# A change to a kernel

A Trainium2 kernel in raw Bass. Each change is traced through the code before it is run; then its result is given, and at the end why.

## The inputs

From the reference program:

~~~python
D_MODEL = 1024
BATCH = 1
SEQ = 512
DEPTH = 1
FOURIER_GROUPS = 4
FOURIER_WIDTH = D_MODEL // 2
FOURIER_GROUP_DIM = FOURIER_WIDTH // FOURIER_GROUPS
MLA_HEADS = 8
QK_NOPE_DIM = 64
QK_ROPE_DIM = 32
V_HEAD_DIM = (D_MODEL // 2) // MLA_HEADS
Q_LORA_RANK = 384
KV_LORA_RANK = 256
Q_BLOCK = 128
ROPE_THETA = 10000.0
D_FF = 2816
NORM_EPS = 1e-6
N_ADA = 9
W_IN_COLS = FOURIER_WIDTH + Q_LORA_RANK + KV_LORA_RANK + QK_ROPE_DIM + 2 * D_MODEL
SPLIT_1 = FOURIER_WIDTH
SPLIT_2 = SPLIT_1 + Q_LORA_RANK
SPLIT_3 = SPLIT_2 + KV_LORA_RANK
SPLIT_4 = SPLIT_3 + QK_ROPE_DIM
HEAD_DIM = 64
NSA_HEADS = 8
NSA_KV = 2
DSA_HEADS = 8
IDX_HEADS = 4
IDX_DIM = 64
CMP_LEN = 32
CMP_STRIDE = 16
CMP_HIDDEN = 2 * HEAD_DIM
SLC_LEN = 64
SLC_TOPN = 16
WIN = 512
DSA_TOPK = 256
D_FF_2 = 4 * D_MODEL
D_MIX = (NSA_HEADS + DSA_HEADS) * HEAD_DIM
EPS = 1e-6
SLC_Q_BLOCK = 16
NEG = -1e30
NSA_COLS = [NSA_HEADS * HEAD_DIM] + [NSA_KV * HEAD_DIM] * 6 + [NSA_HEADS * 3]
D_IN = sum(IN_COLS)
def setup_inputs(seed=0):
    out = dict(first_inputs(seed))
    for name, value in second_inputs(seed + 1).items():
        if name != "x":
            out[name + "_2"] = value
    return out
def setup_inputs(seed=0):
    import zlib
    import numpy as np
    out = dict(_drawn_inputs(seed))
    spreads = {}
    factors = {'ada_b': 4.127,
     'ffn1_norm': 8.0,
     'mix_norm': 8.0,
     'q_norm': 8.0,
     'w_q_up': 8.0,
     'kv_norm': 8.0,
     'w_kv_up': 4.817,
     'w_mla_out': 4.517,
     'ffn2_norm': 8.0,
     'b_ada_2': 3.469,
     'g_pre_mix_2': 4.467,
     'g_post_mix_2': 8.0,
     'g_pre_ffn_2': 8.0,
     'g_post_ffn_2': 8.0,
     'cmp_pe_k_2': 8.0,
     'cmp_pe_v_2': 56.514,
     'cmp_w1_k_2': 3.105,
     'cmp_w2_k_2': 3.165}
    for name, (base, spread) in spreads.items():
        noise = np.random.default_rng([zlib.crc32(name.encode()), seed]).standard_normal(out[name].shape)
        drawn = base * np.exp(spread * noise) if base else spread * noise
        out[name] = __import__('jax').numpy.asarray(drawn.astype(out[name].dtype))
    for name, factor in factors.items():
        out[name] = (out[name] * factor).astype(out[name].dtype)
    return out
~~~

## The kernel

This version passes the check below. Parts that the changes do not touch are left out, as marked.

~~~python
from contextlib import ExitStack
import numpy as np
import concourse.bass as bass
from concourse import mybir
F32 = mybir.dt.float32
F32R = mybir.dt.float32r
I32 = mybir.dt.int32
ALU = mybir.AluOpType
ACT = mybir.ActivationFunctionType
AX = mybir.AxisListType.X
P = 128
D = 1024
T = 512
NC = D // P
# ... lines 15 to 20 left out
NSA_HEADS, NSA_KV, HD = 8, 2, 64
IDX_HEADS = 4
CMP_LEN, CMP_STRIDE = 32, 16
N_CMP = (T - CMP_LEN) // CMP_STRIDE + 1
TOPK = min(256, T // 4)
NEG = -1e30
TAKEN = -3e38
# ... lines 28 to 35 left out
I2 = dict(qn=0, kc=512, vc=640, ks=768, vs=896, kw=1024, vw=1152, gl=1280, qd=1304, kd=1816, vd=1880,
# ... lines 37 to 51 left out
W_CMP = W_IN2 + 11
W_OUT2 = W_CMP + 4
# ... lines 54 to 65 left out
def constants():
# ... lines 67 to 76 left out
    k[:, K_CAUSAL:K_CAUSAL + T] = np.where(np.arange(T)[None, :] <= p + T - P, 0, NEG)
    for qc in range(NQ):
        n = np.arange(32)[None, :]
        seen = (n * CMP_STRIDE + CMP_LEN - 1 <= qc * P + p) & (n < N_CMP)
        k[:, K_CADD + 32 * qc:K_CADD + 32 * qc + 32] = np.where(seen, 0, NEG)
# ... lines 82 to 92 left out
def build(nc, a, out, debug=None):
# ... lines 94 to 96 left out
    def place(name, shape, dt=F32, at=None):
        n = 4 * int(np.prod(shape[1:]))
        if at is None:
            at = used[0]
            used[0] += -(-n // 32) * 32
        return nc.alloc_sbuf_tensor_at(name, shape, dt, offset=at)
    def sem(name):
        return ctx.enter_context(nc.semaphore(name))
# ... lines 105 to 108 left out
    h_hi = place("h_hi", [P, NC, T], F32R)
    h_lo = place("h_lo", [P, NC, T], F32R)
# ... lines 111 to 121 left out
    tt = place("tt", [P, 2, T])
# ... lines 123 to 126 left out
    def at(kb):
        assert arena + kb * KB <= end, kb
        return int(arena + kb * KB)
# ... lines 130 to 159 left out
    qn = place("qn", [P, 4, T], at=at(0))
    ks = place("ks", [P, 2, T], at=at(8))
    kw = place("kw", [P, 2, T], at=at(12))
    qd = place("qd", [P, 4, T], at=at(16))
    kd = place("kd", [P, T], at=at(24))
    v2 = place("v2", [P, NQ, 320], at=at(26))
    score = place("score", [P, 1152], at=at(31))
# ... lines 167 to 174 stand in the diff
    vcmp = place("vcmp", [P, 2, 64], at=at(63))
    w2sb = place("w2sb", [P, 3, 64], at=at(63.5))
# ... lines 177 to 182 stand in the diff
    kc = place("kc", [P, T + CMP_STRIDE], at=at(76))
    vc = place("vc", [P, T + CMP_STRIDE], at=at(78.25))
    qi = place("qi", [P, 2, T], at=at(80.5))
    ki = place("ki", [P, T], at=at(84.5))
    relu = place("relu", [P, 2, T], at=at(86.5))
    small2 = place("small2", [P, 64], at=at(90.5))
    y2 = place("y2", [P, NC, T], at=at(64))
# ... lines 190 to 194 left out
    ps = ctx.enter_context(nc.psum_tensor("ps", [P, 8, 512], F32))
    B_ADA, B_NORM, B_NORM2 = 4, 5, 6
    raw_in = [sem("raw_in0"), sem("raw_in1")]
    hi_done = sem("hi_done")
    split_done = sem("split_done")
    tile_used = sem("tile_used")
    x_in, kst_in, vec_in, pos_in, w2_in = sem("x_in"), sem("kst_in"), sem("vec_in"), sem("pos_in"), sem("w2_in")
    set_up = sem("set_up")
    x_tr, vec_tr, vec_ready, c_ready = sem("x_tr"), sem("vec_tr"), sem("vec_ready"), sem("c_ready")
    ada_in = [sem("ada_in0"), sem("ada_in1")]
    ada_summed, ada_mm, mod_read, fac_ready = sem("ada_summed"), sem("ada_mm"), sem("mod_read"), sem("fac_ready")
    dve_step, act_step, pool_step = sem("dve_step"), sem("act_step"), sem("pool_step")
    x_ready, y_ready = sem("x_ready"), sem("y_ready")
    n_sq, n_acc, n_sum, n_std, n_rb = (sem(f"norm_{s}") for s in ("sq", "acc", "sum", "std", "rb"))
    l_sq, l_acc, l_sum, l_std, l_rb = (sem(f"lat_{s}") for s in ("sq", "acc", "sum", "std", "rb"))
    h_t, h_hi_done, h_lo_done = sem("h_t"), sem("h_hi_done"), sem("h_lo_done")
    l_t, l_hi_done, l_lo_done = sem("l_t"), sem("l_hi_done"), sem("l_lo_done")
    ffn = [{s: sem(f"ffn{i}_{s}") for s in ("gu", "silu", "hid", "down")} for i in (1, 2)]
    f3 = {s: sem(f"ffn3_{s}") for s in ("up", "relu", "sq", "hid", "down")}
    win_mm, win_hi, win_free = sem("win_mm"), sem("win_hi"), sem("win_free")
    ang, tab_ready, sin_done = sem("ang"), sem("tab_ready"), sem("sin_done")
    rp_mm, rp_raw, rp_rot, rp_out = sem("rp_mm"), sem("rp_raw"), sem("rp_rot"), sem("rp_out")
    kv_mm, kv_ev, kr_copied = sem("kv_mm"), sem("kv_ev"), sem("kr_copied")
    at_s, at_nm, at_exp, at_p, at_tr, at_ev, at_pv = (sem(f"at_{s}") for s in ("s", "nm", "exp", "p", "tr", "ev", "pv"))
    o_hi_done, o_lo_done = sem("o_hi_done"), sem("o_lo_done")
    gate_mm, gate_done, yb_mm, yb_read, yb_sum, yb_hi, yb_lo = (
        sem(s) for s in ("gate_mm", "gate_done", "yb_mm", "yb_read", "yb_sum", "yb_hi", "yb_lo"))
    wo_mm = sem("wo_mm")
# ... lines 223 to 228 stand in the diff
    wo2_mm = sem("wo2_mm")
    ident = kst[:, K_ID:K_ID + P]
    block = ctx.enter_context(nc.Block())
    def w2d(w):
        return w.rearrange("o (k p) m -> p (o k) m", p=P)
    def tile_plan():
        t = {}
# ... lines 236 to 260 left out
        t[W_IN2 + 1] = parts(("kd", HD), ("kd", HD), ("ki", HD), ("ki", HD))
# ... lines 262 to 266 left out
        for j, name in enumerate(("ks", "kw")):
            t[W_IN2 + 7 + j] = parts(*(((name, HD * g), HD) for g in (0, 0, 1, 1)))
        t[W_IN2 + 9] = whole(w_in2[:, :, I2["qd"]:I2["qd"] + 256])
        t[W_IN2 + 10] = whole(w_in2[:, :, I2["qd"] + 256:I2["qd"] + 512])
        for j, name in enumerate(("cmp_w1_k_2", "cmp_w1_v_2")):
            src = a[name].rearrange("o (l d) j -> d (o l) j", d=HD)
            for u in range(2):
                part = src[:, 16 * u:16 * u + 16, :]
                t[W_CMP + 2 * j + u] = [(part, 0, P, 0), (part, 0, P, HD)], 16, P
# ... lines 276 to 293 left out
    def signal(ins, s, i, per, tiles=1):
        ins.then_inc(tile_used, tiles) if i % per == per - 1 else ins.then_inc(s, 1)
    def wait_product(eng, s, i, per, n0, tiles=1, before=0):
        if i % per == per - 1:
            eng.wait_ge(tile_used, n0 + (i // per + 1) * tiles)
# ... lines 299 to 302 left out
    def wait_rot2(eng, i):
        if ROT2[i][1]:
            eng.wait_ge(tile_used, ROT2[i][0] + 1)
        else:
            eng.wait_ge(rp_mm, 6 + sum(1 - last for _, last in ROT2[:i + 1]))
    @block.sync
    def _(sp):
# ... lines 310 to 334 left out
        for i in range(2):
# ... lines 336 to 365 left out
            else:
                for n in range(W_IN2, W_FFN3):
                    load_tile(n)
                    if n == W_CMP:
# ... lines 370 to 389 left out
    def _(pool):
        def split(n, kc, cols, i=0, per=0, first=False, rows=P):
            size = kc * cols
            src, hi, lo = (t[0:rows, n % 2, 0:size] for t in (raw, w_hi, w_lo))
            pool.wait_ge(raw_in[n % 2], i * (8 * per) + arrived[n])
            if not first:
                pool.wait_ge(tile_used, i * per + (n - 1))
            pool.tensor_tensor(hi[:, 0:8], src[:, 0:8], ones[:, 0:8], ALU.mult)
            hi_rest, src_rest = hi[:, 8:size], src[:, 8:size]
            pool.tensor_scalar(hi_rest, src_rest, 1.0, 1.0, ALU.mult, ALU.mult).then_inc(hi_done, 1)
            pool.wait_ge(hi_done, i * per + (n + 1))
            pool.tensor_tensor(lo, src, hi.bitcast(F32), ALU.subtract).then_inc(split_done, 1)
# ... lines 402 to 428 left out
    def half_of(t, h, c=None):
        r = HD * (h % 2)
        return t[r:r + HD] if c is None else t[r:r + HD, c]
    def causal_mask(qc):
        return kst[:, K_CAUSAL + T - P * (qc + 1):K_CAUSAL + T]
    SCORE_AT = [None, 0, 256, 640]
    def dsa_mask(qc):
        return causal_mask(0) if qc == 0 else score[:, SCORE_AT[qc]:SCORE_AT[qc] + P * (qc + 1)]
    def block2_units():
        units = []
        for h in range(NSA_HEADS):
            g = h // (NSA_HEADS // NSA_KV)
            for b, k in enumerate((ks, kw)):
                units.append(dict(
                    q=(lambda h, qc: half_of(qn, h, h // 2)[:, P * qc:P * qc + P]),
                    k=(lambda h, n, k=k, g=g: half_of(k, h, g)[:, 0:n]), h=h,
                    width=lambda qc: P * (qc + 1), mask=causal_mask, scale=HD ** -0.5,
                    gate=(lambda qc, h=h, b=b: gsig[:, qc, 3 * h + 1 + b:3 * h + 2 + b]),
                    v=(lambda h, c, b=b, g=g: v2[:, c, P * b + HD * g:P * b + HD * g + HD]), causal=True,
                    first=b == 0, last=b == 1, cmp=g if b == 0 else None))
        for h in range(8):
            units.append(dict(
                q=(lambda h, qc: half_of(qd, h, h // 2)[:, P * qc:P * qc + P]),
                k=(lambda h, n: half_of(kd, h)[:, 0:n]), h=h,
                width=lambda qc: P * (qc + 1), mask=dsa_mask, scale=HD ** -0.5, gate=None,
                v=(lambda h, c: v2[:, c, 256:320]), causal=True, first=True, last=True, cmp=None))
        return units
    ATT = [dict(units=mla_units(), t0=0, u0=0, c0=0, pt=pt1, p=p1, small=small1),
# ... lines 457 to 461 left out
    def _(pe):
        def mm3(o, wh, wl, xh, xl, start, stop):
            pe.matmul(o, wh, xh, start=start, stop=False)
            pe.matmul(o, wh, xl, start=False, stop=False)
            return pe.matmul(o, wl, xh, start=False, stop=stop)
        def group(o, n, kc, cols, c0, m, xh, xl, k0=0, start=True, stop=True):
            wh, wl = slot(w_hi, n, kc, cols), slot(w_lo, n, kc, cols)
            for k in range(kc):
                last = mm3(o, wh[:, k, c0:c0 + m], wl[:, k, c0:c0 + m], xh[:, k0 + k], xl[:, k0 + k],
# ... lines 471 to 502 left out
        def run_ffn(i):
# ... lines 504 to 506 left out
            for half, (n0, it0, iters) in enumerate(halves):
# ... lines 508 to 512 left out
                with pe.Fori(0, iters) as it:
                    for u in range(2):
# ... lines 515 to 520 left out
                        last.then_inc(tile_used, 1)
# ... lines 522 to 527 left out
                with pe.Fori(0, 2) as jj:
                    for jo in range(2):
                        pe.wait_ge(x_ready, jj * 4 + (x0 + 2 * jo - 2))
                        for u in range(2):
# ... lines 532 to 536 left out
                            last.then_inc(tile_used, 1)
# ... lines 538 to 548 left out
        for j, outs in enumerate((((0, P), (P, P)), ((0, P), (P, P)), ((0, P), (64, QK)), ((0, P), (P, P)), ((0, P), (P, P)))):
            n = W_MIX + j
            pe.wait_ge(split_done, n + 1)
            for c0, m in outs:
                last = win_group(g, n, NC, plan[n][2], c0, m, h_hi, h_lo)
# ... lines 554 to 561 left out
        for gr in range(4):
            for sp2 in range(2):
                pe.wait_ge(win_free, g - 3)
                if sp2 == 0:
                    pe.wait_ge(win_free, 7 + gr)
                for c in range(2):
                    s = slice(P * (2 * sp2 + c), P * (2 * sp2 + c) + P)
                    last = mm3(ps[:, g % 4, 256 * c:256 * c + 256], u_hi[:, gr, s], u_lo[:, gr, s], ch, cl, True, True)
# ... lines 570 to 572 left out
        for gr in range(4):
            pe.wait_ge(win_free, max(g - 3, 18))
            for j in range(2):
                th, tl = slot(w_hi, W_DFT_S + j, 4, T), slot(w_lo, W_DFT_S + j, 4, T)
                for c in range(NQ):
                    lo = (a_lo_0, a_lo_1)[c // 2][:, c % 2, gr, P * j:P * j + P]
                    last = mm3(ps[:, g % 4], a_hi[:, c, gr, P * j:P * j + P], lo, th[:, c], tl[:, c],
                               j == 0 and c == 0, j == 1 and c == NQ - 1)
            signal(last, win_mm, gr, 4, tiles=2)
# ... lines 582 to 591 left out
        def rot(r, lhs, rows, src):
            pe.wait_ge(rp_raw, r + 1)
            if r >= 2:
                pe.wait_ge(rp_out, r - 1)
            pe.matmul(ps[0:rows, 2 + r % 2], lhs, src[0:rows, r % 2], start=True, stop=True).then_inc(rp_rot, 1)
# ... lines 597 to 615 left out
        for c in range(NQ):
            i = MLA_HEADS + c
            pe.wait_ge(kv_ev, i - 2)
            for k in range(2):
                s = slice(P * c, P * c + P)
                last = mm3(ps[:, 5 + i % 3], ln_hi[:, 3 + k, s], ln_lo[:, 3 + k, s],
                           vh[:, k, :, NOPE:P], vl[:, k, :, NOPE:P], k == 0, k == 1)
            signal(last, kv_mm, i, MLA_HEADS + NQ)
        def attention(att):
            units, t0, u0, pt = att["units"], att["t0"], att["u0"], att["pt"]
# ... lines 626 to 634 left out
            def transposes(t):
# ... lines 636 to 639 left out
                for c in range(x["width"](qc) // P):
                    last = pe.transpose(ps[:, B_T[t % 2], P * c:P * c + P],
                                        att["p"][:, t % 3, P * c:P * c + P], ident)
                last.then_inc(at_tr, 1)
            def values(u):
                x = units[u]
                h = x["h"]
                r = HD * (h % 2)
                pair = pairs_done(units, u - 1) if u else 0
                o = ps[r:r + HD, B_O[pair % 2]]
                pe.wait_ge(at_ev, t0 + 4 * u + 4)
                if x["first"] and h % 2 == 0 and pair >= 2:
                    pe.wait_ge(o_lo_done, att["c0"] + pair - 1)
# ... lines 653 to 670 left out
        pe.wait_ge(rp_out, 9)
        pe.wait_ge(kv_ev, MLA_HEADS + NQ)
        pe.wait_ge(kr_copied, 8)
        attention(ATT[0])
        for i in range(16):
# ... lines 676 to 680 left out
            last = group(ps[:, i % 4], n, NC, 256, P * (i % 2), P, h_hi, h_lo)
# ... lines 682 to 690 left out
        for i in range(8):
# ... lines 692 to 695 left out
            signal(group(ps[:, i % 4], n, NC, 256, P * (i % 2), P, h_hi, h_lo), wo_mm, i, 2)
# ... lines 697 to 708 left out
        def proj(n, half):
            i = 9 + r[0]
            pe.wait_ge(rp_raw, i - 1)
            signal(group(ps[:, i % 2], n, NC, 256, P * half, P, h_hi, h_lo), rp_mm, half, 2)
# ... lines 713 to 727 left out
        for c in range(NQ):
            s = slice(P * c, P * c + P)
            for j, (cols, c0) in enumerate(((256, 0), (92, 256))):
# ... lines 731 to 733 left out
                for k in range(NC):
                    last = mm3(ps[:, 6 + c % 2, c0:c0 + cols], h_hi[:, k, s], h_lo[:, k, s], th[:, k], tl[:, k],
                               k == 0, k == NC - 1)
            signal(last, nat_mm, c, NQ, tiles=2)
        pe.wait_ge(rp_out, 9 + 4)
# ... lines 739 to 754 left out
        pe.wait_ge(ix_relu, 11)
        group(ps[:, 6], n, NC, 256, P, P, h_hi, h_lo).then_inc(tile_used, 1)
        for j in range(4):
            next_tile(W_IN2 + 7 + j)
            for c in range(2):
                proj(W_IN2 + 7 + j, c)
        flush()
# ... lines 762 to 782 stand in the diff
                             start=True, stop=True)
        last.then_inc(cm_kv, 1)
        pe.wait_ge(cm_kv_ev, 1)
        pe.wait_ge(rp_out, 9 + 17)
        for qc in range(NQ):
            if qc >= 2:
                pe.wait_ge(cm_sub, qc - 1)
            for h in range(NSA_HEADS):
                gr = h // 4
                last = pe.matmul(ps[:, 5 - qc % 2 + 2 * (h % 2), 32 * (h // 2):32 * (h // 2) + 32],
                                 half_of(qn, h, h // 2)[:, P * qc:P * qc + P],
                                 half_of(kcmp, h)[:, 32 * gr:32 * gr + 32], start=True, stop=True)
            last.then_inc(cm_s, 1)
        for qc in range(NQ):
# ... lines 797 to 799 left out
            for gr in range(2):
                last = pe.transpose(ps[:, 3 * (qc % 2), P * gr:P * gr + P], cs[:, qc % 2, P * gr:P * gr + P], ident)
            last.then_inc(cm_tr, 1)
        pe.wait_ge(cm_ev, NQ)
        attention(ATT[1])
        pe.wait_ge(o_lo_done, 12)
        for i in range(8):
# ... lines 807 to 811 left out
            signal(group(ps[:, i % 4], n, NC, 256, P * (i % 2), P, h_hi, h_lo), wo2_mm, i, 2)
# ... lines 813 to 815 left out
        for half in range(2):
# ... lines 817 to 819 left out
            with pe.Fori(0, 4) as it:
                for u in range(2):
                    pe.wait_ge(split_done, it * 2 + (n0 + u + 1))
                    pe.wait_ge(f3["relu"], it * 4 + (16 * half - 2 + 2 * u + START))
                    for m in range(2):
                        last = group(ps[:, 2 * u + m], n0 + u, NC, 256, P * m, P, h_hi, h_lo)
                        if m == 0:
                            last.then_inc(f3["up"], 1)
                    last.then_inc(tile_used, 1)
            pe.wait_ge(f3["hid"], 16 * half + 16 + START)
            n1 = n0 + 8
            with pe.Fori(0, 2) as jj:
                for jo in range(2):
                    pe.wait_ge(y_ready, jj * 4 + (8 * half + 8 + 2 * jo - 2))
                    for u in range(2):
# ... lines 835 to 839 left out
                        last.then_inc(tile_used, 1)
        norm_sum(7)
        for m in range(NC):
# ... lines 843 to 845 left out
            for c in range(NQ):
                last = pe.transpose(ps[:, m % 4, P * c:P * c + P], xT[:, m, P * c:P * c + P], ident)
# ... lines 848 to 859 left out
    def mod_high(act, i, shift):
        for m in range(NC):
            act.wait_ge(h_t, 8 * i + m + 1)
            act.activation(h_hi[:, m], tt[:, m % 2], ACT.Identity, bias=mod[:, shift + m:shift + m + 1]).then_inc(h_hi_done, 1)
    @block.scalar
    def _(act):
        def step(ins):
            steps[0] += 1
            ins.then_inc(act_step, 1)
            act.wait_ge(act_step, steps[0])
        steps = [0]
        def rows(v, lo, n, r, c=0):
# ... lines 872 to 875 left out
        for name, n, r in (("ffn1_norm", 8, V_FFN1), ("mix_norm", 8, V_MIX), ("ffn2_norm", 8, V_FFN2),
                           ("final_norm", 8, V_FINAL), ("q_norm", 3, V_QN), ("kv_norm", 2, V_KVN), ("ada_b", 72, V_ADA1)):
            rows(a[name], 0, n, r)
        for name, n, r in (("b_ada_2", 48, V_ADA2), ("g_pre_mix_2", 8, V_PREMIX), ("g_post_mix_2", 8, V_POSTMIX),
                           ("g_pre_ffn_2", 8, V_PREFFN), ("g_post_ffn_2", 8, V_POSTFFN)):
            rows(a[name], 0, n, r - P, 1)
        for j, name in enumerate(("cmp_pe_k_2", "cmp_pe_v_2")):
            for u in range(2):
                act.dma_start(pe_nat[:, j, HD * u:HD * u + HD], a[name].rearrange("o l d -> (o l) d")).then_inc(vec_in, 16)
# ... lines 885 to 890 left out
        def run_ffn(i):
            f = ffn[i]
            for half, (n0, it0, iters) in enumerate(ffn_tiles(i)[0]):
                with act.Fori(0, iters) as it:
                    for m in range(2):
                        act.wait_ge(f["gu"], it * 2 + (2 * it0 + 1)) if m == 0 else act.wait_ge(tile_used, it * 2 + (n0 + 1))
# ... lines 897 to 906 left out
        for j in range(4):
            wait_product(act, win_mm, 6 + j, 2, W_MIX)
            act.copy(u_hi[:, j], ps[:, (6 + j) % 4]).then_inc(win_hi, 1)
# ... lines 910 to 913 left out
        for j in range(5):
            act.wait_ge(l_t, j + 1)
            act.copy(ln_hi[:, j], tt[:, j % 2]).then_inc(l_hi_done, 1)
        for j in range(8):
            g = 10 + j
            wait_product(act, win_mm, j, 8, W_DFT_D, before=5)
            act.copy(a_hi[:, 2 * (j % 2):2 * (j % 2) + 2, j // 2, :],
                     ps[:, g % 4].rearrange("p (c m) -> p c m", c=2)).then_inc(win_hi, 1)
        for j in range(4):
            g = 18 + j
            wait_product(act, win_mm, j, 4, W_DFT_S, tiles=2, before=12)
            act.copy(u_hi[:, j], ps[:, g % 4]).then_inc(win_hi, 1)
        def sines(tab, src):
            b = src
            act.wait_ge(ang, 2 * b + 1)
            act.activation(tab[:, 0], tt[:, 0], ACT.Sin, scale=0.5).then_inc(sin_done, 1)
            act.wait_ge(ang, 2 * b + 2)
            act.activation(tab[:, 1], tt[:, 1], ACT.Sin, scale=-0.5, bias=eps[:, 1:2]).then_inc(sin_done, 1)
        act.wait_ge(l_t, 5)
        act.dma_start(pos1[:], a["positions"].broadcast_to([P, T])).then_inc(pos_in, 16)
        sines(tab1, 0)
        for r in range(9):
            if r >= 2:
                act.wait_ge(rp_out, r - 1)
            if r == 0:
                act.wait_ge(win_free, 30)
                act.copy(rp_raw1[0:QK, 0], kr_raw[:]).then_inc(rp_raw, 1)
            else:
                wait_product(act, rp_mm, r - 1, 4, W_QUP)
                act.copy(rp_raw1[0:QK, r % 2], ps[0:QK, r % 2]).then_inc(rp_raw, 1)
        for i in range(MLA_HEADS + NQ):
            wait_product(act, kv_mm, i, MLA_HEADS + NQ, W_KVUP)
            if i < MLA_HEADS:
                act.copy(k_all[0:NOPE, i], ps[0:NOPE, 5 + i % 3]).then_inc(kv_ev, 1)
            else:
                act.copy(v_all[:, i - MLA_HEADS], ps[:, 5 + i % 3]).then_inc(kv_ev, 1)
        def attention(att, oh, first_chunk):
            units, t0, u0, pt, p, small = (att[k] for k in ("units", "t0", "u0", "pt", "p", "small"))
            np_ = pt.shape[1]
            steps = 4 * len(units)
            def exps(t):
                x, qc = units[t // 4], t % 4
                w = x["width"](qc)
                act.wait_ge(at_nm, t0 + t + 1)
                if t >= 3:
                    act.wait_ge(at_tr, t0 + t - 2)
                src = ps[:, B_S[t % 3], 0:w] if x["mask"] is None else p[:, t % 3, 0:w]
                act.activation(p[:, t % 3, 0:w], src, ACT.Exp, bias=small[:, 8 + t % 8:9 + t % 8], scale=x["scale"],
                               accum_out=small[:, 16 + t % 8:17 + t % 8]).then_inc(at_exp, 1)
            def turn(t):
                x, qc = units[t // 4], t % 4
                u = t // 4
                n = x["width"](qc) // P
                act.wait_ge(at_tr, t0 + t + 1)
                if u >= np_:
                    act.wait_ge(at_pv, u0 + u - np_ + 1)
                act.copy(pt[:, u % np_, 0:n, P * qc:P * qc + P],
                         ps[:, B_T[t % 2], 0:P * n].rearrange("p (c q) -> p c q", q=P)).then_inc(at_ev, 1)
            def out_high(u):
                x = units[u]
                if x["last"] and x["h"] % 2:
                    act.wait_ge(at_pv, u0 + u + 1)
                    pair = pairs_done(units, u) - 1
                    act.copy(oh[:, pair], ps[:, B_O[pair % 2]]).then_inc(o_hi_done, 1)
            for t in range(steps + 4):
                if t < steps:
                    exps(t)
                if 2 <= t < steps + 2:
                    turn(t - 2)
                if t >= 7 and (t - 3) % 4 == 0:
                    out_high((t - 7) // 4)
        act.wait_ge(l_lo_done, 5)
        attention(ATT[0], o_hi, 0)
# ... lines 987 to 989 left out
        for i in range(8):
            act.wait_ge(yb_sum, i + 1)
            act.copy(h_hi[:, i], tt[:, i % 2]).then_inc(yb_hi, 1)
# ... lines 993 to 1000 left out
        act.dma_start(pos2[:], a["positions_2"].broadcast_to([P, T])).then_inc(pos_in, 16)
        sines(tab2, 1)
        def raw_copy(i):
            wait_rot2(act, i)
            act.wait_ge(rp_out, 9 + i - 1)
            act.copy(rp_raw2[:, (9 + i) % 2], ps[:, (9 + i) % 2]).then_inc(rp_raw, 1)
# ... lines 1007 to 1013 left out
            if j >= 2:
                act.wait_ge(ix_acc, j - 1)
            w = P * (2 + j // 4)
            act.activation(relu[:, j % 2, 0:w], ps[:, 6 + j % 2, 0:w], ACT.Relu).then_inc(ix_relu, 1)
        for i in range(4, 9):
            raw_copy(i)
        act.wait_ge(tile_used, W_IN2 + 7)
# ... lines 1021 to 1040 stand in the diff
        for qc in range(NQ):
            act.wait_ge(cm_tr, qc + 1)
            act.copy(ptc[:, :, P * qc:P * qc + P],
                     ps[:, 3 * (qc % 2), 0:2 * P].rearrange("p (g q) -> p g q", g=2)).then_inc(cm_ev, 1)
        attention(ATT[1], h_hi, 0)
        norm_squares(act, 5, y_ready, 0, y2)
        norm_root(act, 5)
# ... lines 1048 to 1050 left out
        for half in range(2):
            n0 = W_FFN3 + 16 * half
            with act.Fori(0, 4) as it:
                for j in range(4):
                    u, m = j // 2, j % 2
                    act.wait_ge(f3["up"], it * 2 + (8 * half + u + 1)) if m == 0 else act.wait_ge(tile_used, it * 2 + (n0 + u + 1))
# ... lines 1057 to 1061 left out
    def _(dve):
        count = [0]
        def step(ins):
            count[0] = count[0] + 1
            ins.then_inc(dve_step, 1)
            dve.wait_ge(dve_step, count[0])
# ... lines 1068 to 1094 left out
        def modulated(i, factor, shift):
            for m in range(NC + 1):
                if m < NC:
                    if m >= 2:
                        dve.wait_ge(h_lo_done, 8 * i + m - 1)
                    dve.scalar_tensor_tensor(tt[:, m % 2], xT[:, m], column(fac, factor + m), rb[:],
                                             ALU.mult, ALU.mult).then_inc(h_t, 1)
                if m >= 1:
# ... lines 1103 to 1105 left out
                    dve.scalar_tensor_tensor(h_lo[:, k], tt[:, k % 2], column(mod, shift + k), h_hi[:, k].bitcast(F32),
                                             ALU.add, ALU.subtract).then_inc(h_lo_done, 1)
        def ada_step(s, i=0, per=0):
# ... lines 1109 to 1113 left out
            step(dve.tensor_scalar(ada_sum[:, b], ada[:, b, 0], cT[:, c, 0:1], None, ALU.mult))
            for j in range(1, NC):
                ins = dve.scalar_tensor_tensor(ada_sum[:, b], ada[:, b, j], cT[:, c, j:j + 1], ada_sum[:, b],
                                               ALU.mult, ALU.add)
# ... lines 1118 to 1138 left out
        def gained(dst, scale_at, gain):
            step(dve.scalar_tensor_tensor(fac[:, dst:dst + 8], mod[:, scale_at:scale_at + 8], 1.0, vec[:, gain:gain + 8],
                                          ALU.add, ALU.mult))
# ... lines 1142 to 1144 left out
        def add_product(bank, m, factor):
            dve.scalar_tensor_tensor(xT[:, m], ps[:, bank], column(fac, factor + m), xT[:, m],
                                     ALU.mult, ALU.add).then_inc(x_ready, 1)
        def run_ffn(i):
            f = ffn[i]
            for half, (n0, it0, iters) in enumerate(ffn_tiles(i)[0]):
# ... lines 1151 to 1153 left out
                with dve.Fori(0, iters) as it:
# ... lines 1155 to 1157 left out
                    for m in range(2):
                        dve.wait_ge(f["silu"], it * 2 + (2 * it0 + m + 1 + START))
                        dve.wait_ge(f["gu"], it * 2 + (2 * it0 + 2)) if m == 0 else dve.wait_ge(tile_used, it * 2 + (n0 + 2))
                        k = 2 * it + m
                        dve.wait_ge(f["hid"], it * 2 + (2 * it0 + m + START))
                        step(dve.tensor_tensor(tt[:, m], sg[:, m], ps[:, 2 + m], ALU.mult))
                        step(dve.tensor_copy(g_hi[:, bass.ds(k, 1)], tt[:, m:m + 1]))
                        dve.tensor_tensor(g_lo[:, bass.ds(k, 1)], tt[:, m:m + 1], g_hi[:, bass.ds(k, 1)].bitcast(F32),
                                          ALU.subtract).then_inc(f["hid"], 1)
                count[0] = start + per * iters
                if i == 0 and half == 0:
                    read_mod(16, 40, V_ADA1 + 16, ADA_START + 12)
                    step(dve.tensor_scalar(fac[:, A_G1:A_G1 + 8], mod[:, 16:24], 0.5, None, ALU.mult))
                x0 = ((X_F1A, X_F1B), (X_F2A, X_F2B))[i][half]
                n1 = n0 + 2 * iters
                def down(m):
# ... lines 1174 to 1176 left out
                    dve.wait_ge(tile_used, n1 + 2 * (m // 2) + 2)
# ... lines 1178 to 1188 left out
        step(dve.tensor_scalar(fac[:, A_G3:A_G3 + 8], mod[:, 64:72], 0.5, None, ALU.mult))
# ... lines 1190 to 1205 left out
        for j in range(4):
            dve.wait_ge(win_hi, j + 1)
            dve.tensor_tensor(u_lo[:, j], ps[:, (6 + j) % 4], u_hi[:, j].bitcast(F32), ALU.subtract).then_inc(win_free, 1)
# ... lines 1209 to 1212 left out
        for j in range(6):
            if j < 5:
                if j >= 2:
                    dve.wait_ge(l_lo_done, j - 1)
                dve.scalar_tensor_tensor(tt[:, j % 2], lat[:, j], column(vec, V_QN + j), (std if j < 3 else rb)[:],
                                         ALU.mult, ALU.mult).then_inc(l_t, 1)
            if j >= 1:
# ... lines 1220 to 1222 left out
                dve.tensor_tensor(ln_lo[:, k], tt[:, k % 2], ln_hi[:, k].bitcast(F32), ALU.subtract).then_inc(l_lo_done, 1)
        for j in range(8):
            g = 10 + j
            dve.wait_ge(win_hi, 4 + j + 1)
            sp2, gr = j % 2, j // 2
            dve.tensor_tensor((a_lo_0, a_lo_1)[sp2][:, :, gr, :], ps[:, g % 4].rearrange("p (c m) -> p c m", c=2),
                              a_hi[:, 2 * sp2:2 * sp2 + 2, gr, :].bitcast(F32), ALU.subtract).then_inc(win_free, 1)
        for j in range(4):
            dve.wait_ge(win_hi, 12 + j + 1)
            dve.tensor_tensor(u_lo[:, j], ps[:, (18 + j) % 4], u_hi[:, j].bitcast(F32), ALU.subtract).then_inc(win_free, 1)
# ... lines 1233 to 1235 left out
        def angles(b, pos, tab):
            freq = column(kst, K_FREQ + b)
            dve.wait_ge(pos_in, 16 * (b + 1))
            step(dve.tensor_copy(tt[:, 0], pos))
            step(dve.tensor_scalar(tt[:, 0], tt[:, 0], freq, None, ALU.mult))
            magic = 1.5 * 2.0 ** 23
            step(dve.tensor_scalar(tt[:, 1], tt[:, 0], float(1 / (2 * np.pi)), magic, ALU.mult, ALU.add))
            step(dve.tensor_scalar(tt[:, 1], tt[:, 1], -magic, None, ALU.add))
# ... lines 1244 to 1246 left out
            for c in (c1, c2, c3):
                step(dve.scalar_tensor_tensor(tt[:, 0], tt[:, 1], -c, tt[:, 0], ALU.mult, ALU.add))
            dve.tensor_scalar(tt[:, 0], tt[:, 0], 1.0, None, ALU.mult).then_inc(ang, 1)
            dve.wait_ge(ang, 2 * b + 1)
            dve.scalar_tensor_tensor(tt[:, 1], tt[:, 0], -1.0, tt[:, 0], ALU.mult, ALU.max).then_inc(ang, 1)
            dve.wait_ge(sin_done, 2 * b + 2)
            step(dve.scalar_tensor_tensor(tt[:, 0], tab[:, 0], 2.0, tab[:, 1], ALU.mult, ALU.mult))
            step(dve.scalar_tensor_tensor(tt[:, 1], tab[:, 0], -2.0, tab[:, 0], ALU.mult, ALU.mult))
            step(dve.tensor_scalar(tab[:, 0], tt[:, 1], 1.0, None, ALU.add))
            step(dve.tensor_copy(tab[:, 1], tt[:, 0]))
        angles(0, pos1[:], tab1)
        def rotate(r, rows, src, tab, dst):
            dve.wait_ge(rp_raw, r + 1)
            dve.wait_ge(rp_out, r)
            step(dve.tensor_tensor(tt[0:rows, 0], src[0:rows, r % 2], tab[0:rows, 0], ALU.mult))
            dve.wait_ge(rp_rot, r + 1)
            step(dve.tensor_tensor(tt[0:rows, 1], ps[0:rows, 2 + r % 2], tab[0:rows, 1], ALU.mult))
            dve.tensor_tensor(dst, tt[0:rows, 0], tt[0:rows, 1], ALU.add).then_inc(rp_out, 1)
        rotate(0, QK, rp_raw1, tab1, kr_raw[:])
        dve.wait_ge(rp_out, 1)
        for h in range(MLA_HEADS):
# ... lines 1268 to 1282 stand in the diff
                x, qc = units[t // 4], t % 4
                w = x["width"](qc)
                dve.wait_ge(at_s, t0 + t + 1)
                s = ps[:, B_S[t % 3], 0:w]
                mx = small[:, t % 8:t % 8 + 1]
                if x["mask"] is None:
                    step(dve.tensor_reduce(mx, s, AX, ALU.max))
                else:
                    if t >= 3:
                        dve.wait_ge(at_tr, t0 + t - 2)
                    step(dve.tensor_tensor_reduce(out=p[:, t % 3, 0:w], in0=s, in1=x["mask"](qc), scale=1.0, scalar=-3e38,
                                                  op0=ALU.add, op1=ALU.max, accum_out=mx))
                dve.tensor_scalar(small[:, 8 + t % 8:9 + t % 8], mx, -x["scale"], None, ALU.mult).then_inc(at_nm, 1)
            def normalised(t):
                x, qc = units[t // 4], t % 4
                w = x["width"](qc)
                dve.wait_ge(at_exp, t0 + t + 1)
                rs = small[:, 24 + t % 8:25 + t % 8]
                step(dve.reciprocal(rs, small[:, 16 + t % 8:17 + t % 8]))
                pr = p[:, t % 3, 0:w]
                if x["gate"] is None:
                    dve.tensor_scalar(pr, pr, rs, None, ALU.mult).then_inc(at_p, 1)
                else:
                    dve.tensor_scalar(pr, pr, rs, x["gate"](qc), ALU.mult, ALU.mult).then_inc(at_p, 1)
            def out_low(u):
                x = units[u]
                if x["last"] and x["h"] % 2:
                    pair = pairs_done(units, u) - 1
# ... lines 1311 to 1317 stand in the diff
                if 1 <= t < steps + 1:
# ... lines 1319 to 1327 stand in the diff
        for m in range(NC):
            dve.wait_ge(gate_done, m + 1)
            step(dve.tensor_tensor(ya[:, m], ya[:, m], gate[:, m], ALU.mult))
        for m in range(NC + 1):
            if m < NC:
                wait_product(dve, yb_mm, m, 4, W_MLA)
                dve.wait_ge(gate_done, 16)
                dve.tensor_tensor(gate[:, m], ps[:, m % 4], gate[:, 8 + m], ALU.mult).then_inc(yb_read, 1)
# ... lines 1336 to 1338 left out
                dve.tensor_tensor(tt[:, m % 2], gate[:, m], ya[:, m], ALU.add).then_inc(yb_sum, 1)
            if m >= 1:
# ... lines 1341 to 1343 left out
                dve.tensor_tensor(h_lo[:, k], tt[:, k % 2], h_hi[:, k].bitcast(F32), ALU.subtract).then_inc(yb_lo, 1)
        def mix_out(m):
            wait_product(dve, wo_mm, m, 2, W_OUT)
            dve.scalar_tensor_tensor(xT[:, m], ps[:, m % 4], column(mod, 40 + m), xT[:, m],
                                     ALU.mult, ALU.add).then_inc(x_ready, 1)
# ... lines 1349 to 1355 left out
        for dst, g, v in ((A_POSTMIX, 72 + 16, V_POSTMIX), (A_POSTFFN, 72 + 40, V_POSTFFN)):
            step(dve.tensor_tensor(fac[:, dst:dst + 8], mod[:, g:g + 8], vec[:, v:v + 8], ALU.mult))
        norm_inverse(3)
        def final_norm(m):
            dve.scalar_tensor_tensor(xT[:, m], xT[:, m], column(vec, V_FINAL + m), rb[:],
                                     ALU.mult, ALU.mult).then_inc(x_ready, 1)
        chunks_then_add(4, final_norm)
        norm_inverse(4)
        modulated(3, A_PREMIX, 72)
        dve.wait_ge(h_lo_done, 32)
        angles(1, pos2[:], tab2)
        for t in (kc, vc):
# ... lines 1368 to 1373 stand in the diff
        rotate2(1, qi[:, 1])
        rotate2(2, kd[:])
        rotate2(3, ki[:])
        for c in range(NQ):
            dve.wait_ge(nat_sig, c + 1)
            b = 6 + c % 2
            step(dve.tensor_copy(v2[:, c, 0:256], ps[:, b, 0:256]))
            step(dve.tensor_copy(v2[:, c, 256:320], ps[:, b, 280:344]))
            dve.tensor_scalar(wsc[:, c, :], ps[:, b, 344:348], IDX_HEADS ** -0.5 * 64 ** -0.5, None, ALU.mult).then_inc(nat_ev, 1)
        dve.wait_ge(nat_ev, NQ)
        for j in range(12):
            qc, h = 1 + j // 4, j % 4
            w = P * (qc + 1)
            s = score[:, SCORE_AT[qc]:SCORE_AT[qc] + w]
            dve.wait_ge(ix_relu, j + 1)
            if h == 0:
                dve.tensor_scalar(s, relu[:, j % 2, 0:w], wsc[:, qc, 0:1], None, ALU.mult).then_inc(ix_acc, 1)
            else:
                dve.wait_ge(ix_acc, j)
                dve.scalar_tensor_tensor(s, relu[:, j % 2, 0:w], wsc[:, qc, h:h + 1], s, ALU.mult, ALU.add).then_inc(ix_acc, 1)
# ... lines 1394 to 1404 stand in the diff
                dve.wait_ge(vc_ev, 1)
            dve.wait_ge(rp_out, 9 + 9)
            v = src[:].rearrange("p (a b) -> p b a", b=CMP_STRIDE)
            for c in range(2):
                pe_col = vec[:, V_PE + 32 * j + 16 * c:V_PE + 32 * j + 16 * c + 16].unsqueeze(2).broadcast_to([P, 16, 32])
                dve.tensor_tensor(tt[:, c].rearrange("p (l n) -> p l n", n=32), v[:, :, c:c + 32], pe_col,
                                  ALU.add).then_inc(blk_t, 1)
# ... lines 1412 to 1430 stand in the diff
        def per_head(col, qc):
            return c8[:, col, :].unsqueeze(2).broadcast_to([P, 8, 32])
        def mask8(first, qc):
            return kst[:, first + 32 * qc:first + 32 * qc + 32].unsqueeze(1).broadcast_to([P, 8, 32])
        def heads(t):
            return t.rearrange("p (h n) -> p h n", n=32)
        def cmp_scores(qc):
# ... lines 1438 to 1441 left out
            for odd in range(2):
                mask = kst[:, K_CADD + 32 * qc:K_CADD + 32 * qc + 32].unsqueeze(1).broadcast_to([P, 4, 32])
                ins = dve.tensor_tensor(s[:, odd:8:2], heads(ps[:, 5 - qc % 2 + 2 * odd, 0:128]), mask, ALU.add)
            step(ins)
            step(dve.tensor_reduce(c8[:, 0, :], s, AX, ALU.max))
            dve.tensor_tensor(s, s, per_head(0, qc), ALU.subtract).then_inc(cm_sub, 1)
        def cmp_probs(qc):
            s = heads(cs[:, qc % 2])
            dve.wait_ge(cm_exp, qc + 1)
            step(dve.tensor_reduce(c8[:, 1, :], s, AX, ALU.add))
            step(dve.reciprocal(c8[:, 1, :], c8[:, 1, :]))
            g = gsig[:, qc, :].rearrange("p (h b) -> p h b", b=3)[:, :, 0]
            step(dve.tensor_tensor(c8[:, 2, :], c8[:, 1, :], g, ALU.mult))
            step(dve.tensor_tensor(s, s, mask8(K_CMUL, qc), ALU.mult))
            dve.tensor_tensor(s, s, per_head(2, qc), ALU.mult).then_inc(cm_p, 1)
        for qc in range(NQ + 1):
            if qc < NQ:
                cmp_scores(qc)
# ... lines 1460 to 1466 stand in the diff
        def add_normed(factor, first):
            def chunk(m):
                if m:
                    dve.wait_ge(x_ready, first + m)
                step(dve.scalar_tensor_tensor(tt[:, m % 2], y2[:, m], column(fac, factor + m), rb[:], ALU.mult, ALU.mult))
                dve.tensor_tensor(xT[:, m], xT[:, m], tt[:, m % 2], ALU.add).then_inc(x_ready, 1)
            return chunk
# ... lines 1474 to 1479 left out
        for half in range(2):
            n0 = W_FFN3 + 16 * half
            start = count[0]
            with dve.Fori(0, 4) as it:
                count[0] = it * 4 + start
                for j in range(4):
# ... lines 1486 to 1488 left out
                    dve.tensor_tensor(tt[:, j % 2], sg3[:, j], sg3[:, j], ALU.mult).then_inc(f3["sq"], 1)
                    dve.wait_ge(f3["sq"], it * 4 + (16 * half + j + 1 + START))
                    step(dve.tensor_copy(g_hi[:, bass.ds(k, 1)], tt[:, j % 2:j % 2 + 1]))
                    dve.tensor_tensor(g_lo[:, bass.ds(k, 1)], tt[:, j % 2:j % 2 + 1], g_hi[:, bass.ds(k, 1)].bitcast(F32),
                                      ALU.subtract).then_inc(f3["hid"], 1)
            count[0] = start + 16
            n1 = n0 + 8
            def down(m):
                dve.wait_ge(tile_used, n1 + 2 * (m // 2) + 2)
# ... lines 1498 to 1533 left out
~~~

## The check

Each version is built for the chip and then run in the instruction-level simulator with its race detector on. The run must end, and the outputs must be finite and agree with the reference within bounds. A version can fail by a data race, a semaphore race, a deadlock, NaN or inf, wrong values, a read of memory that it has not written, or a refusal by the build. The simulator fills memory that was never written with NaN and refuses most reads of bytes that still belong to an earlier tile. The race detector takes semaphore waits and drains, with what follows from them, as order. Queue order serves between TensorE's matmuls and transposes, except in the row-tile case below; on another engine it does not order a compute instruction's write after an earlier compute instruction's read, whatever the distance. It also counts as data races, when nothing orders them, two engines on one PSUM bank and 32-partition quadrant, reads included; two matmuls from different row tiles of one tiling mode into one bank and quadrant; and two Pool instructions in which different Q7 cores both read or both write the same 16 partitions, the cores being counted from each operand's start partition. A wait on an engine's compute instruction covers its earlier compute instructions. Most reads of SBUF or PSUM bytes last written under another tensor's name are refused, padding included.

## Change 1, to the kernel above

~~~diff
--- before.py
+++ after.py
@@ -167,8 +167,8 @@
     ptc = place("ptc", [P, NSA_KV, T], at=at(36))
     p2 = place("p2", [P, 3, T], at=at(40))
     pt2 = place("pt2", [P, 2, NQ, T], at=at(46))
-    blk_hi = place("blk_hi", [P, 2, 32, 32], F32R, at=at(46))
-    blk_lo = place("blk_lo", [P, 2, 32, 32], F32R, at=at(54))
+    blk_hi = place("blk_hi", [P, CMP_LEN, NSA_KV, 32], F32R, at=at(46))
+    blk_lo = place("blk_lo", [P, CMP_LEN, NSA_KV, 32], F32R, at=at(54))
     gsig = place("gsig", [P, NQ, 24], at=at(62))
     wsc = place("wsc", [P, NQ, 4], at=at(62.5))
     kcmp = place("kcmp", [P, 64], at=at(62.75))
@@ -177,6 +177,7 @@
     hid_k = place("hid_k", [P, 2, 32], at=at(64.25))
     hid_v = place("hid_v", [P, 2, 4, 32], at=at(64.5))
     cs = place("cs", [P, 2, 256], at=at(65.5))
+    hid_nat = place("hid_nat", [HD, 2, P], at=at(65.5))
     c8 = place("c8", [P, 4, 8], at=at(67.5))
     tab2 = place("tab2", [P, 2, T], at=at(68))
     rp_raw2 = place("rp_raw2", [P, 2, T], at=at(72))
@@ -223,6 +224,7 @@
     nat_mm, nat_sig, nat_ev = sem("nat_mm"), sem("nat_sig"), sem("nat_ev")
     ix_mm, ix_relu, ix_acc, score_ready = sem("ix_mm"), sem("ix_relu"), sem("ix_acc"), sem("score_ready")
     vc_ev, blk_t, blk_hi_done, blk_lo_done = sem("vc_ev"), sem("blk_t"), sem("blk_hi_done"), sem("blk_lo_done")
+    cm_hid, cm_hid_ev, blk_clear = sem("cm_hid"), sem("cm_hid_ev"), sem("blk_clear")
     cm_gelu, cm_kv, cm_kv_ev = sem("cm_gelu"), sem("cm_kv"), sem("cm_kv_ev")
     cm_s, cm_sub, cm_exp, cm_p, cm_tr, cm_ev = (sem(f"cmp_{s}") for s in ("s", "sub", "exp", "p", "tr", "ev"))
     out_tr, out_ev, out_done = sem("out_tr"), sem("out_ev"), sem("out_done")
@@ -762,21 +764,20 @@
         for j in range(2):
             pe.wait_ge(blk_lo_done, j + 1)
             pe.wait_ge(vc_ev, 1)
-            if j:
-                pe.wait_ge(cm_gelu, 1)
             for u in range(2):
                 n = W_CMP + 2 * j + u
                 next_tile(n)
                 wh, wl = slot(w_hi, n, 16, P), slot(w_lo, n, 16, P)
-                for gr in range(2):
-                    rows = slice(HD * gr, HD * gr + HD)
-                    for l in range(16):
-                        last = mm3(ps[:, (5, 7)[gr], 0:32], wh[rows, l], wl[rows, l],
-                                   blk_hi[rows, j, 16 * u + l], blk_lo[rows, j, 16 * u + l],
-                                   u == 0 and l == 0, u == 1 and l == 15)
+                for l in range(16):
+                    bh, bl = (t[:, 16 * u + l].rearrange("p g n -> p (g n)") for t in (blk_hi, blk_lo))
+                    last = mm3(ps[0:2 * 32, (5, 7)[j], 0:P], bh, bl, wh[:, l], wl[:, l],
+                               u == 0 and l == 0, u == 1 and l == 15)
                 last.then_inc(tile_used, 1)
+        for j in range(2):
+            pe.wait_ge(cm_gelu, j + 1)
+            pe.transpose(ps[:, (3, 1)[j], 0:HD], hid_nat[:, j], ident[0:HD, 0:HD]).then_inc(cm_hid, 1)
         pe.wait_ge(w2_in, 48)
-        pe.wait_ge(cm_gelu, 2)
+        pe.wait_ge(cm_hid_ev, 2)
         pe.matmul(ps[:, 6, 0:64], w2sb[:, 0:2, :], hid_k[:, :, :], start=True, stop=True)
         for gr in range(2):
             last = pe.matmul(ps[:, 6, 64 + 64 * gr:128 + 64 * gr], hid_v[:, gr, :, :], w2sb[:, 2, :],
@@ -1021,20 +1022,19 @@
         act.copy(vc[:, 0:T], ps[:, 6]).then_inc(vc_ev, 1)
         for i in range(9, 17):
             raw_copy(i)
-            if i in (12, 14):
-                j = (i - 12) // 2
+            if i in (12, 16):
+                j = (i - 12) // 4
+                act.wait_ge(blk_clear, 2)
                 act.wait_ge(blk_t, 2 * j + 2)
-                act.copy(blk_hi[:, j].rearrange("p l n -> p (l n)"), tt[:].rearrange("p a b -> p (a b)")).then_inc(blk_hi_done, 1)
+                if j:
+                    act.wait_ge(tile_used, W_CMP + 2)
+                for gr in range(2):
+                    rows = slice(HD * gr, HD * gr + HD)
+                    last = act.copy(blk_hi[rows, :, gr, :], tt[rows].rearrange("p a (l n) -> p (a l) n", n=32))
+                last.then_inc(blk_hi_done, 1)
         for j in range(2):
             act.wait_ge(tile_used, W_CMP + 2 * j + 2)
-            if j == 0:
-                for gr in range(2):
-                    last = act.activation(hid_k[:, gr, 0:N_CMP], ps[:, (5, 7)[gr], 0:N_CMP], ACT.Gelu_apprx_tanh)
-            else:
-                for gr in range(2):
-                    for rep in range(4):
-                        last = act.activation(hid_v[:, gr, rep, 0:N_CMP], ps[:, (5, 7)[gr], 0:N_CMP], ACT.Gelu_apprx_tanh)
-            last.then_inc(cm_gelu, 1)
+            act.activation(hid_nat[:, j], ps[0:HD, (5, 7)[j], 0:P], ACT.Gelu_apprx_tanh).then_inc(cm_gelu, 1)
         for qc in range(NQ):
             act.wait_ge(cm_sub, qc + 1)
             act.activation(cs[:, qc % 2], cs[:, qc % 2], ACT.Exp, scale=HD ** -0.5).then_inc(cm_exp, 1)
@@ -1268,15 +1268,7 @@
             dve.tensor_copy(k_all[NOPE:QK, h], kr_raw[NOPE:QK]).then_inc(kr_copied, 1)
         for h in range(MLA_HEADS):
             rotate(1 + h, QK, rp_raw1, tab1, q_all[:, h])
-        ROUNDS = TOPK // 8
-        def select_round(i):
-            qc, r = 1 + i // ROUNDS, i % ROUNDS
-            s = score[:, SCORE_AT[qc]:SCORE_AT[qc] + P * (qc + 1)]
-            step(dve.max(c8[:, 3, :], s))
-            step(dve.match_replace(out=s, in_to_replace=c8[:, 3, :], in_values=s, imm_value=TAKEN))
-            if r == ROUNDS - 1:
-                step(dve.tensor_scalar(s, s, TAKEN / 2, NEG, ALU.is_gt, ALU.mult))
-        def attention(att, oh, ol, selects=0):
+        def attention(att, oh, ol, between=None):
             units, t0, u0, pt, p, small = (att[k] for k in ("units", "t0", "u0", "pt", "p", "small"))
             steps = 4 * len(units)
             def maxima(t):
@@ -1311,7 +1303,6 @@
                     dve.wait_ge(o_hi_done, att["c0"] + pair + 1)
                     dve.tensor_tensor(ol[:, pair], ps[:, B_O[pair % 2]], oh[:, pair].bitcast(F32),
                                       ALU.subtract).then_inc(o_lo_done, 1)
-            done = 0
             for t in range(steps + 5):
                 if t < steps:
                     maxima(t)
@@ -1319,9 +1310,8 @@
                     normalised(t - 1)
                 if t >= 8 and (t - 4) % 4 == 0:
                     out_low((t - 8) // 4)
-                if done < selects:
-                    select_round(done)
-                    done += 1
+                if between and t % 3 == 2:
+                    between(1)
         dve.wait_ge(rp_out, 9)
         dve.wait_ge(l_hi_done, 5)
         attention(ATT[0], o_hi, o_lo)
@@ -1368,6 +1358,9 @@
             step(dve.memset(t[:, T:T + CMP_STRIDE], 0.0))
         step(dve.memset(hid_k[:], 0.0))
         step(dve.memset(hid_v[:], 0.0))
+        for t in (blk_hi, blk_lo):
+            dve.memset(t[:].bitcast(F32), 0.0).then_inc(blk_clear, 1)
+        dve.wait_ge(blk_clear, 2)
         def rotate2(i, dst):
             rotate(9 + i, P, rp_raw2, tab2, dst)
         rotate2(0, qi[:, 0])
@@ -1394,11 +1387,27 @@
             if h == 3:
                 dve.wait_ge(ix_acc, j + 1)
                 step(dve.tensor_tensor(s, s, causal_mask(qc), ALU.add))
+        ROUNDS = TOPK // 8
+        def select_round(i):
+            qc, r = 1 + i // ROUNDS, i % ROUNDS
+            s = score[:, SCORE_AT[qc]:SCORE_AT[qc] + P * (qc + 1)]
+            step(dve.max(c8[:, 3, :], s))
+            step(dve.match_replace(out=s, in_to_replace=c8[:, 3, :], in_values=s, imm_value=TAKEN))
+            if r == ROUNDS - 1:
+                step(dve.tensor_scalar(s, s, TAKEN / 2, NEG, ALU.is_gt, ALU.mult))
+        selected = [0]
+        def select(rounds):
+            for _ in range(min(rounds, 3 * ROUNDS - selected[0])):
+                select_round(selected[0])
+                selected[0] += 1
         for i in range(4):
             rotate2(4 + i, qn[:, i])
+            select(2)
         rotate2(8, kc[:, 0:T])
+        select(2)
         for i, (t, c) in enumerate(((ks, 0), (ks, 1), (kw, 0), (kw, 1))):
             rotate2(9 + i, t[:, c])
+            select(2)
         def blocks(j):
             src = (kc, vc)[j]
             if j:
@@ -1412,19 +1421,27 @@
         def blocks_low(j):
             dve.wait_ge(blk_t, 2 * j + 2)
             dve.wait_ge(blk_hi_done, j + 1)
-            dve.tensor_tensor(blk_lo[:, j].rearrange("p l n -> p (l n)"), tt[:].rearrange("p a b -> p (a b)"),
-                              blk_hi[:, j].rearrange("p l n -> p (l n)").bitcast(F32), ALU.subtract).then_inc(blk_lo_done, 1)
+            for gr in range(2):
+                rows = slice(HD * gr, HD * gr + HD)
+                last = dve.tensor_tensor(blk_lo[rows, :, gr, :], tt[rows].rearrange("p a (l n) -> p (a l) n", n=32),
+                                         blk_hi[rows, :, gr, :].bitcast(F32), ALU.subtract)
+            last.then_inc(blk_lo_done, 1)
             dve.wait_ge(blk_lo_done, j + 1)
         dve.wait_ge(rp_out, 9 + 13)
         blocks(0)
         blocks_low(0)
-        rotate2(13, qd[:, 0])
-        rotate2(14, qd[:, 1])
-        dve.wait_ge(rp_out, 9 + 15)
+        for i in range(4):
+            rotate2(13 + i, qd[:, i])
+            select(2)
+        dve.wait_ge(rp_out, 9 + 17)
         blocks(1)
+        select(4)
         blocks_low(1)
-        rotate2(15, qd[:, 2])
-        rotate2(16, qd[:, 3])
+        dve.wait_ge(cm_hid, 1)
+        dve.tensor_copy(hid_k[:, :, 0:N_CMP], ps[:, 3, 0:HD].rearrange("p (g n) -> p g n", n=32)[:, :, 0:N_CMP]).then_inc(cm_hid_ev, 1)
+        dve.wait_ge(cm_hid, 2)
+        dve.tensor_copy(hid_v[:, :, :, 0:N_CMP], ps[:, 1, 0:HD].rearrange("p (g n) -> p g n", n=32)[:, :, 0:N_CMP]
+                        .unsqueeze(2).broadcast_to([P, NSA_KV, 4, N_CMP])).then_inc(cm_hid_ev, 1)
         dve.wait_ge(cm_kv, 1)
         step(dve.tensor_copy(kcmp[:], ps[:, 6, 0:64]))
         dve.tensor_copy(vcmp[:].rearrange("p g d -> p (g d)"), ps[:, 6, 64:192]).then_inc(cm_kv_ev, 1)
@@ -1460,7 +1477,7 @@
             if qc >= 1:
                 cmp_probs(qc - 1)
         dve.wait_ge(rp_out, 9 + 17)
-        attention(ATT[1], h_hi, h_lo, selects=3 * ROUNDS)
+        attention(ATT[1], h_hi, h_lo, between=select)
         def out2(m):
             wait_product(dve, wo2_mm, m, 2, W_OUT2)
             dve.tensor_copy(y2[:, m], ps[:, m % 4]).then_inc(y_ready, 1)
~~~

### Trace

1. Hunks, in order.
- `blk_hi`/`blk_lo`: shape becomes [P,32,2,32], still 8 KB each, at 46 and 54 KB.
- New `hid_nat` [64,2,128] at 65.5 KB, 1 KB, over `cs`.
- New semaphores `cm_hid`, `cm_hid_ev`, `blk_clear`.
- PE: blocks become the stationary operand; output `ps[0:64,(5,7)[j],0:P]`; the `cm_gelu` wait between the two j goes; transposes into banks 3 and 1; the w2 matmuls wait on `cm_hid_ev` 2.
- ACT: `blk_hi` copies at i = 12 and 16, per half; one Gelu per j into `hid_nat`.
- DVE: `select_round` moves; `attention` takes `between`.
- DVE: memsets of `blk_hi`, `blk_lo` through `.bitcast(F32)`.
- DVE: `select` rounds between rotations; `blocks_low` per half; all `qd` rotations before `blocks(1)`; copies into `hid_k`, `hid_v`.

2. Values. For group gr, rows 64gr..64gr+63 of `blk[:, l, gr, :]` hold data and the other rows hold zero. The weight tile carries w1 in both halves (`(part, 0, P, 0), (part, 0, P, HD)`). With `bh` [128,64] stationary and `wh[:, l]` [128,128] moving, out[(g n), j] sums over group g's rows only. `mm3` forms bh·wh + bh·wl + bl·wh, the same three products as before. Gelu gives [64,128]; the transpose gives [128,(g n)]; columns 0:31 per group are copied and column 31 keeps the memset zero. Accumulation starts at u=0, l=0 and runs 32 taps in one bank per j. The arithmetic matches.

3. Select count: 8+2+8+8+4 = 30 before attention. ROUNDS = 128//8 = 16, total 48, so 18 remain. `between(1)` fires at t = 2, 5, ..., the 18th at t = 53. The first unit with `dsa_mask` is unit 16, t = 64. Each round ends in `step`, so the masks are complete. `c8[:, 3, :]` is apart from columns 0 to 2 used by `cmp_scores` and `cmp_probs`. `score` is finished before the first `select(2)`, its last add being a `step`.

4. Does `blk_clear` order the memsets? ACT waits `blk_clear` 2 and DVE waits for it itself. Earlier users of 46–62 KB are in left-out lines; the memsets stand after `dve.wait_ge(h_lo_done, 32)` and beside the memsets of `kc` and `hid_k` in the same arena. `pt2` overlays `blk_*` later; its first write follows `cm_ev`, after all block matmuls.

5. Are the memsets legal producers? The operand is an F32 view of an F32R tensor, written by DVE into SBUF, under the tensor's own name. Half of what the F32R matmuls read now comes from this write, where every other printed F32R operand is written with F32R output (`pool.tensor_scalar(hi_rest, ...)`, `act.copy(h_hi...)`). The Trainium skill does not say whether the build demands a rounding producer for float32r operands; the printed lines cannot decide it, and it stays the open build risk.

6. Reuse of `blk_hi` for j=1. ACT waits `tile_used >= W_CMP + 2`, reached when the last j=0 matmul completes. Its copy also waits `blk_t` 4, which follows DVE's `blocks_low(0)` and its wait `blk_lo_done` 1, so DVE's read of `blk_hi` is done. `blk_lo` for j=1 is written after `blk_hi_done` 2, hence after the j=0 matmuls.

7. `tt` reuse. `blocks_low(0)` waits `blk_hi_done` 1 (ACT's read done) and `blk_lo_done` 1 before `rotate2(13)` rewrites `tt`. `blocks(1)` follows `rp_out >= 26`. `select(4)` touches only `score` and `c8`. Each `last.then_inc` covers the gr=0 instruction of the same engine.

8. Deadlock? ACT at i=12 waits `blk_t` 2, which needs `rp_out` 22, which needs `raw_copy(12)`, already issued. At i=16 it waits `blk_t` 4, needing `rp_out` 26 from `raw_copy(16)`, and `tile_used` W_CMP+2, needing PE's j=0, which needs `blk_lo_done` 1. PE j=1 needs `blk_lo_done` 2, fed by that copy. Gelu 0 follows the copy; PE waits `cm_gelu` 1 only after j=1. DVE waits `cm_hid` after `blocks_low(1)`. The bodies of `flush` and `next_tile` are left out. Every printed wait has its producer ahead of it.

9. Banks 5 and 7. Bank 7 was read by the index relus and bank 6 by the `vc` copy; `pe.wait_ge(vc_ev, 1)` covers ACT's earlier reads. Gelu 0 reads bank 5 while PE writes bank 7, so the removed `cm_gelu` wait is not needed. The score matmuls into banks 5/7 follow `cm_kv_ev`, after both Gelus.

10. Banks 3 and 1 for the transposes. Bank 3 holds rotations `2 + r % 2`, read by DVE in `rotate`; bank 1 holds projections read by `raw_copy`. Transpose 0 follows PE's wait `blk_lo_done` 2, a DVE instruction after `rp_out >= 26`; transpose 1 waits `cm_gelu` 2, an ACT instruction after `raw_copy(16)`. DVE's copy from bank 3 runs beside the write to bank 1, a different bank. Later writes to bank 3 (`3 * (qc % 2)`) come after `pe.wait_ge(cm_hid_ev, 2)`. The Trainium skill, "PSUM — Partial Sum Buffer", makes bank × quadrant the unit of collision, and no two engines meet on one here. The transpose uses K=64 rows from partition 0 for both operands; its bank's earlier writers are ordered through the DVE waits just named.

11. `hid_nat` over `cs`. ACT writes `hid_nat[:, j]` before PE reads it (`cm_gelu`). Bytes 65.5–66.5 KB are `cs[:, 0]`, first written by DVE in `cmp_scores(0)`, after `cm_kv` 1, which follows both transposes on PE. Even and odd heads fill all 256 columns on 128 partitions under the name `cs` before the reduce reads them.

12. `hid_k`, `hid_v`: stepped memsets, then DVE copies; the `hid_v` source is [P,2,4,31] with a zero step, one PSUM input. The two `cm_hid_ev` increments come from one engine and PE waits for both. The ACT copy uses [64,32,32] patterns starting at partitions 0 and 64, and DVE's two inputs start in the same quadrant.

13. Weighing. No race, cycle or value fault follows from the printed lines. The riskiest new access is the transpose into bank 3, closed by `pe.wait_ge(blk_lo_done, j + 1)` at j=1. The F32-view memset feeding float32r matmuls remains undecided and is the likeliest way to a refusal. The forecast is a pass.

Verdict before the run: it passes the check (chance of passing: 62 in 100).

### Result

The version passed the check.

## Why change 1 passed

A near version failed with a data race:

~~~text
PsumBankConflict: PSUM bank conflict (core 0): PE WRITE(ps) and the earlier DVE READ(ps) both use PSUM bank 6, partitions 0-31, and nothing orders them: the earlier instruction is DVE instruction #1229 and engine PE is only synchronized with DVE instructions through #1228.
Prior Instruction I-10858 : DVE TensorCopy wait:S[cm_hid]>=1 out=[dt.float32@hid_k_114_set:[[64, 128], [32, 2], [1, 31]]] in=[dt.float32@ps_set+3072:[[4096, 128], [32, 2], [1, 31]]]  update:S[cm_hid_ev]++1
[cut]
~~~

From that version to this one:

~~~diff
--- before.py
+++ after.py
@@ -776,5 +776,5 @@
         for j in range(2):
             pe.wait_ge(cm_gelu, j + 1)
-            pe.transpose(ps[:, 6, HD * j:HD * j + HD], hid_nat[:, j], ident[0:HD, 0:HD]).then_inc(cm_hid, 1)
+            pe.transpose(ps[:, (3, 1)[j], 0:HD], hid_nat[:, j], ident[0:HD, 0:HD]).then_inc(cm_hid, 1)
         pe.wait_ge(w2_in, 48)
         pe.wait_ge(cm_hid_ev, 2)
@@ -1439,7 +1439,7 @@
         blocks_low(1)
         dve.wait_ge(cm_hid, 1)
-        dve.tensor_copy(hid_k[:, :, 0:N_CMP], ps[:, 6, 0:HD].rearrange("p (g n) -> p g n", n=32)[:, :, 0:N_CMP]).then_inc(cm_hid_ev, 1)
+        dve.tensor_copy(hid_k[:, :, 0:N_CMP], ps[:, 3, 0:HD].rearrange("p (g n) -> p g n", n=32)[:, :, 0:N_CMP]).then_inc(cm_hid_ev, 1)
         dve.wait_ge(cm_hid, 2)
-        dve.tensor_copy(hid_v[:, :, :, 0:N_CMP], ps[:, 6, HD:2 * HD].rearrange("p (g n) -> p g n", n=32)[:, :, 0:N_CMP]
+        dve.tensor_copy(hid_v[:, :, :, 0:N_CMP], ps[:, 1, 0:HD].rearrange("p (g n) -> p g n", n=32)[:, :, 0:N_CMP]
                         .unsqueeze(2).broadcast_to([P, NSA_KV, 4, N_CMP])).then_inc(cm_hid_ev, 1)
         dve.wait_ge(cm_kv, 1)
~~~

The tightest place is the pair of `hid_nat` transposes and the DVE copies that empty them. Transpose j=1 waits only on `pe.wait_ge(cm_gelu, j + 1)`, an ACT signal, while the `hid_k` copy starts on `dve.wait_ge(cm_hid, 1)`. Nothing orders that copy with the second transpose. What keeps it right is `ps[:, (3, 1)[j], 0:HD]`: DVE reads bank 3 while PE writes bank 1.

The near version put both results in bank 6, at `HD * j:HD * j + HD`, columns 0:64 and 64:128. Its message names the prior access: I-10858, the `hid_k` copy behind `cm_hid>=1`, reading `ps_set+3072`, which is 6 × 512, bank 6. The PE write is cut from the message; it is likely transpose j=1, since the later bank 6 matmuls stand behind `pe.wait_ge(cm_hid_ev, 2)`.

The rule is in the message and in the Trainium skill, "PSUM — Partial Sum Buffer", which agree that two engines on one bank and 32-partition quadrant collide; the skill adds that disjoint columns of the bank still collide.

Banks 3 and 1 are free by then: `pe.wait_ge(blk_lo_done, j + 1)` at j=1 follows DVE's last `rotate` read of bank 3, and `cm_gelu` follows ACT's last `raw_copy`. The version on the chip: not run.

The trace in hindsight. Step 10 decided it: it placed DVE's bank 3 copy beside the bank 1 write, the pairing that collides in the near version. Step 5's "Half of what the F32R matmuls read" holds for the block operand alone: the weights `wh` and `wl` do not come from the memsets. The counts hold: 8+2+8+8+4 = 30, 48 − 30 = 18, the 18th call at t = 2 + 3·17 = 53, before t = 64. The result settles step 5's doubt: the build accepts the `.bitcast(F32)` memsets feeding float32r matmuls; their behaviour on the chip is not run. Step 4 rested on left-out earlier users of 46–62 KB, step 8 on the unseen `flush` and `next_tile`, step 11 on the left-out head of `cmp_scores`; the run found no race or hang there.

To carry over. When a change adds several PE results that another engine empties one by one, check for each PE write whether a wait covers the reader of the previous result, or whether that reader itself waits for this write; where neither holds and nothing else orders them, the two must lie in different PSUM banks or quadrants, since disjoint columns of one bank still collide.
